# A change to a kernel

A Trainium2 kernel in raw Bass. Each change is traced through the code before it is run; then its result is given, and at the end why.

## The inputs

From the reference program:

~~~python
D_MODEL = 1024
BATCH = 1
SEQ = 2048
DEPTH = 2
HEAD_DIM = 64
BLK = 128
ROPE_THETA = 500000.0
ROT_DIM = HEAD_DIM // 4
EPS = 1e-6
SGU_GROUPS = 8
SGU_WIDTH = SGU_GROUPS * HEAD_DIM
SGU_CHUNK = 128
DIL_GROUPS = ((128, 1), (512, 4), (2048, 16))
DIL_HPG = 4
DIL_HEADS = DIL_HPG * len(DIL_GROUPS)
DIL_WIDTH = DIL_HEADS * HEAD_DIM
SWA_Q_HEADS = 16
SWA_KV_HEADS = 2
SWA_WINDOW = 128
N_GROUPS = 4
EXPERTS_PER_GROUP = 8
N_EXPERTS = N_GROUPS * EXPERTS_PER_GROUP
EXPERT_FF = 256
TOP_K = 2
MOE_BLOCK = 128
N_EVEN = (DEPTH + 1) // 2
N_ODD = DEPTH // 2
IN_EVEN = 2 * SGU_WIDTH + 3 * DIL_WIDTH
OUT_EVEN = SGU_WIDTH + DIL_HPG * HEAD_DIM
EVEN_SPLITS = (SGU_WIDTH, 2 * SGU_WIDTH, 2 * SGU_WIDTH + DIL_WIDTH, 2 * SGU_WIDTH + 2 * DIL_WIDTH)
IN_ODD = (SWA_Q_HEADS + 2 * SWA_KV_HEADS) * HEAD_DIM
OUT_ODD = SWA_Q_HEADS * HEAD_DIM
ODD_SPLITS = (SWA_Q_HEADS * HEAD_DIM, (SWA_Q_HEADS + SWA_KV_HEADS) * HEAD_DIM)
kernel_name = "hybrid_sgu_dilated_swa_sink_hmoe"
~~~

The reference program's inputs, by name, type and shape:

~~~text
x: float32 [1, 2048, 1024]
positions: int32 [1, 2048]
norm_mix: float32 [2, 1024]
norm_ffn: float32 [2, 1024]
w_in_even: float32 [1, 1024, 3328]
w_out_even: float32 [1, 768, 1024]
sgu_norm: float32 [1, 512]
sgu_w: float32 [1, 8, 128, 128]
sgu_b: float32 [1, 8, 128]
qn_dil: float32 [1, 64]
kn_dil: float32 [1, 64]
w_in_odd: float32 [1, 1024, 1280]
w_out_odd: float32 [1, 1024, 1024]
qn_swa: float32 [1, 64]
kn_swa: float32 [1, 64]
sinks: float32 [1, 16]
w_router_g: float32 [2, 1024, 4]
b_router_g: float32 [2, 4]
w_router_e: float32 [2, 4, 1024, 8]
b_router_e: float32 [2, 4, 8]
w_gate: float32 [2, 32, 1024, 256]
w_up: float32 [2, 32, 1024, 256]
w_down: float32 [2, 32, 256, 1024]
~~~

## The kernel

This version passes the check below. Parts that the changes do not touch are left out, as marked.

~~~python
import concourse.bass as bass
from concourse import mybir
from contextlib import ExitStack, contextmanager
import numpy as np
F32 = mybir.dt.float32
F32R = mybir.dt.float32r
BF16 = mybir.dt.bfloat16
I32 = mybir.dt.int32
ACT = mybir.ActivationFunctionType
ALU = mybir.AluOpType
AX = mybir.AxisListType.X
P = 128
T = 2048
D = 1024
DK = D // P
# ... lines 16 to 27 left out
QUAD = 4 * HD
GROUPS, EPG = 4, 8
NE = GROUPS * EPG
FF = 256
NL = GROUPS + NE
# ... lines 33 to 35 left out
class Count:
    def __init__(self, sem, credit=0):
        self.sem, self.credit = sem, credit
class Step:
# ... lines 40 to 42 left out
    def within(self, total):
        return not isinstance(self.n, int) or self.n < total
# ... lines 45 to 51 left out
def until(eng, count, k):
    eng.wait_ge(count.sem, k + count.credit)
def alone(eng, count, k, tick):
    eng.wait_ge(count.sem, k + count.credit)
    eng.sem_inc(tick, 1)
class Chain:
    def __init__(self, eng, sem, tick=None):
        self.eng, self.sem, self.tick = eng, sem, tick
        self.base, self.n = 0, 0
    def link(self, ins):
# ... lines 62 to 64 left out
        if self.tick is not None:
            self.eng.sem_inc(self.tick, 1)
# ... lines 67 to 69 left out
    def meet(self):
        self.eng.wait_ge(self.sem, self.base + self.n)
        if self.tick is not None:
            self.eng.sem_inc(self.tick, 1)
def looped(eng, total, u, tail, step, chain=None, per=0, head=0):
    rounds = (total - tail) // u
# ... lines 76 to 87 left out
    for n in range(rounds * u, total):
        step(Step(n // u, n % u, u))
def rows(ap, n):
# ... lines 91 to 93 left out
    return v[bass.ds(n, 1)].rearrange("a p c -> (a p) c")
class Kernel:
# ... lines 96 to 101 left out
    def phase(self, name):
        sems = []
        with ExitStack() as s:
            def sb(n, shape, dt=F32):
                return s.enter_context(self.nc.sbuf_tensor(f"{name}_{n}", shape, dt))
            def sem(n):
                sems.append(self.nc.alloc_semaphore(name=f"{name}_{n}"))
                return sems[-1]
# ... lines 110 to 112 left out
    def build(self):
        nc = self.nc
        with self.ctx:
# ... lines 116 to 121 left out
            self.expert_w = keep("expert_w", [P, 2, DK * 2 * FF + 2 * D])
            self.where = keep("where", [P, NBMAX], I32)
            self.gates = keep("gates", [P, NBMAX])
            self.ends_i = keep("ends_i", [1, NE + 1], I32)
            self.ps = self.ctx.enter_context(nc.psum_tensor("ps", [P, 4096], F32))
            self.tick = self.ctx.enter_context(nc.semaphore("tick_pool"))
# ... lines 128 to 133 left out
            self.q_d = self.dram("q_d", [T, D])
# ... lines 135 to 140 left out
            self.o1_d = self.dram("o1_d", [T, D])
            self.h_d = [self.dram("h_d", [T, D]), self.out]
            self.hn_d = [self.dram(f"hn{i}_d", [T, D]) for i in range(2)]
# ... lines 144 to 158 left out
            for layer in range(2):
                with nc.sbuf_tensor(f"out_w{layer}", [P, 8 * D], F32) as self.out_w:
                    NK = (6, DK)[layer]
                    self.w_out = self.out_w[:, 0:NK * D].rearrange("p (k n) -> p k n", k=NK)
# ... lines 163 to 168 left out
def setup(K):
    nc, ps = K.nc, K.ps
    with K.phase("s") as (sb, sem, block):
# ... lines 172 to 206 left out
        def _(v):
# ... lines 208 to 214 left out
            own_.link(nc.vector.tensor_tensor(ang[:, :, :], pos[:, :].unsqueeze(2).broadcast_to(shape),
                                              inv[:, :].unsqueeze(1).broadcast_to(shape), ALU.mult))
            magic = 1.5 * 2.0 ** 23
            own_.link(nc.vector.tensor_scalar(turns[:, :, :], ang[:, :, :], float(1 / (2 * np.pi)), magic, ALU.mult, ALU.add))
# ... lines 219 to 221 left out
            for bits in (7, 16, 25, 60):
                part = np.floor(left * 2.0 ** bits) / 2.0 ** bits if bits < 60 else left
                left -= part
                own_.link(nc.vector.scalar_tensor_tensor(rest[:, :, :], turns[:, :, :], -float(part), rest[:, :, :],
                                                         ALU.mult, ALU.add))
            own_.link(nc.vector.tensor_scalar(rest[:, :, :], rest[:, :, :], 3.1415925, -3.1415925, ALU.min, ALU.max))
            nc.vector.scalar_tensor_tensor(ang[:, :, :], rest[:, :, :], -1.0, rest[:, :, :], ALU.mult, ALU.max).then_inc(tab, 1)
        @block.scalar
        def _(a):
            a.wait_ge(tab, 1)
            nc.scalar.activation(table[:, :, 0:HALF], ang[:, :, :], ACT.Sin, scale=-1.0, bias=quarter[:, 0:1]).then_inc(sin_done, 1)
            nc.scalar.activation(table[:, :, HALF:ROT], rest[:, :, :], ACT.Sin).then_inc(sin_done, 1)
def project_in(K, part):
# ... lines 235 to 246 left out
    with K.phase(f"in_{part}") as (sb, sem, block):
        w = sb("w", [P, 2, DK, sum(wd for _, wd in groups)], F32R)
        xt = sb("xt", [P, 2, D])
        hnT = sb("hnT", [P, 2, 2, DK, P], F32R)
        gain = sb("gain", [P, D])
# ... lines 252 to 271 left out
        xn_done, roped = Count(sem("xn_done"), 2), Count(sem("roped"))
        sum_x, rms_x = Count(sem("sum_x"), 1), Count(sem("rms_x"), 2)
        sum_q, rms_q = Count(sem("sum_q")), Count(sem("rms_q"))
        sum_v, rms_v = Count(sem("sum_v")), Count(sem("rms_v"))
        turned, x_high, x_low = Count(sem("turned"), 2), Count(sem("x_high")), Count(sem("x_low"), 1)
        grp, act_out = Count(sem("grp")), Count(sem("act_out"), G)
        stored = Count(sem("stored"), nb)
        vn_done, mixed, gated = Count(sem("vn_done")), Count(sem("mixed")), Count(sem("gated"), 1)
# ... lines 280 to 282 left out
        tp = ps[:, 0:D]
# ... lines 284 to 288 left out
        def _(sp):
            def load(s):
                j, n = s.slot(2), s.n
                alone(sp, turned, n - 1, K.tick_sp)
# ... lines 293 to 296 left out
            def store(s):
                issue(s)
                sp.wait_ge(st, s.n * (16 * stores) + 16 * stores)
                sp.sem_inc(stored.sem, 1)
            def issue(s):
                b, n = s.slot(nb), s.n
                if gating:
                    alone(sp, act_out, n * G + G, K.tick_sp)
                    sp.dma_start(rows(K.v_d, n), val_[:, b, :]).then_inc(st, 16)
                    alone(sp, gated, n + 1, K.tick_sp)
                    sp.dma_start(rows(K.a_d, n), av[:, :]).then_inc(st, 16)
                    return
                alone(sp, roped, n + 1, K.tick_sp)
# ... lines 310 to 313 left out
                for dup in range(2):
                    sp.dma_start(rows(K.k1_d, n).rearrange("p (h d c) -> p h d c", h=2, d=2)[:, :, dup, :],
                                 qk_[:, b, D:D + 2 * HD].rearrange("p (h c) -> p h c", h=2)).then_inc(st, 16)
# ... lines 317 to 326 left out
            sp.sem_inc(stored.sem, stored.credit)
# ... lines 328 to 330 left out
            sp.dma_start(gain[:, :], K.x["norm_mix"][layer:layer + 1].broadcast_to([P, D])).then_inc(par_in, 16)
# ... lines 332 to 355 left out
        def _(a):
# ... lines 357 to 364 left out
            def turn_out(s):
                until(a, turned, s.n + 1)
                nc.scalar.activation(hnT[:, s.slot(2), 0, :, :], tp.rearrange("p (k c) -> p k c", k=DK), ACT.Copy).then_inc(x_high.sem, 1)
            def group_out(s, gi):
# ... lines 369 to 378 left out
                if gating:
                    nc.scalar.activation(val_[:, b, c0 - 2 * SGU:c0 - 2 * SGU + wd], bank(gi), ACT.Copy).then_inc(act_out.sem, 1)
                elif not even and gi == 2:
                    nc.scalar.activation(qk_[:, b, D:D + 2 * HD], bank(gi)[:, 0:2 * HD], ACT.Copy)
                    nc.scalar.activation(val_[:, b, :], bank(gi)[:, 2 * HD:4 * HD], ACT.Copy).then_inc(act_out.sem, 1)
                else:
                    nc.scalar.activation(qk_[:, b, c0:c0 + wd], bank(gi), ACT.Copy).then_inc(act_out.sem, 1)
# ... lines 386 to 394 left out
            a.sem_inc(act_out.sem, act_out.credit)
            a.sem_inc(sum_x.sem, sum_x.credit)
            square(Step(0, 0, 2))
            turn_out(Step(0, 0, 2))
            for _, place, c0, wd, there in pieces:
                a.wait_ge(there, 16)
                nc.scalar.activation(w[:, 0, :, c0:c0 + wd], place, ACT.Copy).then_inc(w_high, 1)
            looped(a, NT, 2, 2, step)
        @block.gpsimd
        def _(g):
            own_ = Chain(g, pool_own, K.tick)
            own_.link(g.memset(power[:, :], -0.5))
            g.sem_inc(rms_x.sem, rms_x.credit)
            def rms(own_, out, total, width, done):
                own_.link(g.tensor_scalar(out, total, 1.0 / width, EPS, ALU.mult, ALU.add))
                g.tensor_tensor(out, out, power[:, 0:1].broadcast_to([P, out.shape[1]]), ALU.pow).then_inc(done.sem, 1)
            def rms_tile(s):
                j = s.slot(2)
                alone(g, sum_x, s.n * 2 + 2, K.tick)
                alone(g, xn_done, s.n - 1, K.tick)
                own_.link(g.tensor_tensor(rx[:, j:j + 1], ssx[:, j, 0:1], ssx[:, j, 1:2], ALU.add))
                rms(own_, rx[:, j:j + 1], rx[:, j:j + 1], D, rms_x)
            def rms_heads(s):
                alone(g, sum_q, s.n + 1, K.tick)
                rms(own_, rq[:, :], ssq[:, :], HD, rms_q)
            def step(s):
                if s.plus(1).within(NT):
                    rms_tile(s.plus(1))
                if gating:
                    alone(g, sum_v, s.n + 1, K.tick)
# ... lines 425 to 428 left out
            if gating:
# ... lines 430 to 432 left out
                g.sem_inc(power_set, 1)
# ... lines 434 to 437 left out
        def _(pe):
# ... lines 439 to 471 left out
            pe.sem_inc(turned.sem, turned.credit)
# ... lines 473 to 482 left out
        def _(v_):
            own_ = Chain(v_, own)
            for c in (xn_done, gated, x_low):
                v_.sem_inc(c.sem, c.credit)
            v_.sem_inc(ready, 1)
            def norm(s):
                j = s.slot(2)
                until(v_, rms_x, s.n + 1)
                nc.vector.scalar_tensor_tensor(xt[:, j, :], xt[:, j, :], rx[:, j:j + 1], gain[:, :], ALU.mult, ALU.mult).then_inc(xn_done.sem, 1)
# ... lines 492 to 496 left out
            def square_heads(s):
                until(v_, act_out, s.n * G + G)
                qk = qk_[:, s.slot(nb), :]
                own_.link(nc.vector.tensor_tensor(sq[:, :], qk, qk, ALU.mult))
                nc.vector.tensor_reduce(ssq[:, :], sq[:, :].rearrange("p (h c) -> p h c", c=HD), AX, ALU.add).then_inc(sum_q.sem, 1)
            def norm_rotate(s):
                heads = qk_[:, s.slot(nb), :].rearrange("p (h c) -> p h c", c=HD)
                until(v_, rms_q, s.n + 1)
                own_.link(nc.vector.tensor_tensor(heads, heads, rq[:, :].unsqueeze(2).broadcast_to([P, NQK, HD]), ALU.mult))
                own_.mark(nc.vector.tensor_tensor(heads[:, 0:NQ, :], heads[:, 0:NQ, :],
                                                  qk_gain[:, 0, :].unsqueeze(1).broadcast_to([P, NQ, HD]), ALU.mult))
                own_.link(nc.vector.tensor_tensor(heads[:, NQ:NQK, :], heads[:, NQ:NQK, :],
                                                  qk_gain[:, 1, :].unsqueeze(1).broadcast_to([P, NQK - NQ, HD]), ALU.mult))
# ... lines 510 to 515 left out
                own_.mark(nc.vector.tensor_tensor(rot[:, 0, :, :], x1, cos, ALU.mult))
                own_.mark(nc.vector.tensor_tensor(rot[:, 1, :, :], x2, sin, ALU.mult))
                own_.mark(nc.vector.tensor_tensor(rot[:, 2, :, :], x2, cos, ALU.mult))
                own_.link(nc.vector.tensor_tensor(rot[:, 3, :, :], x1, sin, ALU.mult))
                own_.mark(nc.vector.tensor_tensor(x1, rot[:, 0, :, :], rot[:, 1, :, :], ALU.subtract))
                own_.link(nc.vector.tensor_tensor(x2, rot[:, 2, :, :], rot[:, 3, :, :], ALU.add))
                v_.sem_inc(roped.sem, 1)
            def v_norm(s):
                until(v_, act_out, s.n * G + 2)
                until(v_, stored, s.n)
                own_.link(nc.vector.tensor_tensor(av[:, :], v[:, :], v[:, :], ALU.mult))
                nc.vector.tensor_reduce(ssv[:, :], av[:, :], AX, ALU.add).then_inc(sum_v.sem, 1)
                until(v_, rms_v, s.n + 1)
                nc.vector.scalar_tensor_tensor(v[:, :], v[:, :], rv[:, 0:1], v_gain[:, :], ALU.mult, ALU.mult).then_inc(vn_done.sem, 1)
            def gate(s):
                until(v_, mixed, s.n + 1)
                own_.link(nc.vector.tensor_tensor(av[:, :].rearrange("p (c d) -> p c d", c=SG),
                                                  mix.rearrange("p (c d) -> p c d", c=SG),
                                                  bsT[:, :].unsqueeze(2).broadcast_to([P, SG, HD]), ALU.add))
                nc.vector.tensor_tensor(av[:, :], av[:, :], u[:, :], ALU.mult).then_inc(gated.sem, 1)
# ... lines 536 to 565 left out
def attend(K, layer):
# ... lines 567 to 570 left out
    U = 6
# ... lines 572 to 582 left out
    QW = QUAD if even else D
# ... lines 584 to 589 left out
    with K.phase(f"att{layer}") as (sb, sem, block):
# ... lines 591 to 605 left out
        summed, oT_out, back, o_out = (sem(n) for n in ("summed", "oT_out", "back", "o_out"))
# ... lines 607 to 618 left out
        def _(sp):
# ... lines 620 to 622 left out
            for c, (g, dil, r, b) in enumerate(blocks):
# ... lines 624 to 628 left out
                if c >= R:
                    sp.wait_ge(summed, (c - R + 2) * JS)
# ... lines 631 to 646 left out
        def _(pe):
# ... lines 648 to 681 left out
            def weigh(n):
# ... lines 683 to 696 left out
                last.then_inc(summed, 1)
# ... lines 698 to 719 left out
        def _(a):
            def turn_out(n):
# ... lines 722 to 725 left out
                if even:
                    nc.scalar.activation(T_[:, :, slot, :], tp, ACT.Copy).then_inc(turned_out, 1)
                    return
                if j == 0:
                    nc.scalar.activation(kT[:, :, slot, :], tk, ACT.Copy)
                nc.scalar.activation(qT[:, :, n % 2, :], tq, ACT.Copy).then_inc(turned_out, 1)
            def exps(n):
# ... lines 733 to 736 left out
                for h in range(4):
                    a.wait_ge(lowered, 4 * n + h + 1)
                    shift = outs[:, n % U, QUAD + h:QUAD + h + 1] if even else negm[:, n % U, h:h + 1]
                    total = outs[:, n % U, QUAD + 4 + h:QUAD + 5 + h] if even else den[:, n % U, h:h + 1]
                    nc.scalar.activation(probs[:, n % 2, h, cols], low[:, n % L, h, cols], ACT.Exp, bias=shift, scale=-1.0,
                                         accum_out=total).then_inc(exped, 1)
            def probs_out(n):
                a.wait_ge(p_turned[1], n + 1)
                if n >= 2:
                    a.wait_ge(summed, n - 1)
                s = slice(halves(n)[0], halves(n)[-1] + 1)
                at = lambda t: t.rearrange("p (h s) c -> p h s c", s=2)[:, :, s, :]
                nc.scalar.activation(at(probsT[:, n % 2, 4:8, :]), at(pp[:, 4:8, :]), ACT.Copy).then_inc(p_out[1], 1)
# ... lines 750 to 759 left out
        def _(v_):
            own_ = Chain(v_, own)
            if not even:
                v_.wait_ge(sinks_in, 16)
                own_.link(nc.vector.tensor_scalar(sinks[:, :], sinks[:, :], -1.0, None, ALU.mult))
                own_.link(nc.vector.tensor_copy(low[:, :, :, 2 * P], sinks[:, :].rearrange("p (j h) -> p j h", h=4)))
            def lower(n):
# ... lines 767 to 775 left out
                for h in range(4):
# ... lines 777 to 780 left out
                    nc.vector.tensor_tensor_reduce(low[:, n % L, h, cols], sc[:, h % 2, h // 2, cols], mask, -SCALE, start,
                                                   ALU.add, ALU.min, least).then_inc(lowered, 1)
            def probs_out(n):
                v_.wait_ge(p_turned[0], n + 1)
                if n >= 2:
                    v_.wait_ge(summed, n - 1)
# ... lines 787 to 789 left out
            def sum_out(n):
                v_.wait_ge(summed, n + 1)
# ... lines 792 to 794 left out
            def out(n):
# ... lines 796 to 804 left out
                nc.vector.tensor_tensor(outs[:, n % U, :].rearrange("p (h c) -> p h c", h=4),
                                        op.rearrange("p (h c) -> p h c", h=4),
                                        rden[:, n % U, :].unsqueeze(2).broadcast_to([P, 4, HD]), ALU.mult).then_inc(o_out, 1)
# ... lines 808 to 817 left out
def project_out(K, layer):
# ... lines 819 to 823 left out
    with K.phase(f"out{layer}") as (sb, sem, block):
        ht = sb("ht", [P, 2, D])
        w = sb("w", [P, 2, NK, D], F32R)
# ... lines 827 to 829 left out
        h2 = sb("h2", [P, 2, D])
        hn = sb("hn", [P, 2, D])
        hnT = sb("hnT", [P, DK, P])
        junk = sb("junk", [P, D], BF16)
        gain = sb("gain", [P, D])
# ... lines 835 to 839 left out
        if even:
            m, dm, wt, wd, ds = (sb(n, [P, s, 4]) for n, s in (("m", 1), ("dm", 3), ("wt", 3), ("wd", 3), ("ds", 1)))
# ... lines 842 to 844 left out
        joined, diffed, weighed = Count(sem("joined")), Count(sem("diffed")), Count(sem("weighed"))
        w_high, w_low = sem("w_high"), sem("w_low")
        c_turned, c_high, c_low = Count(sem("c_turned")), Count(sem("c_high")), Count(sem("c_low"), 2)
        n_turned, n_out = Count(sem("n_turned")), Count(sem("n_out"))
        proj, added, sum_x, rms_x = Count(sem("proj")), Count(sem("added"), 2), Count(sem("sum_x"), 1), Count(sem("rms_x"))
        normed, routed, logged = Count(sem("normed")), Count(sem("routed")), Count(sem("logged"), 1)
        st, stored, st_lg, lg_stored = sem("st"), Count(sem("stored"), 2), sem("st_lg"), Count(sem("lg_stored"), 2)
        cp = ps[:, 0:NK * P]
        np_ = ps[:, 1024:2048]
        yp = ps[:, 2048:3072]
        rp = ps[:, 3072:3072 + NL]
        @block.sync
        def _(sp):
            sp.wait_ge(ready, 1)
            sp.dma_start(gain[:, :], K.x["norm_ffn"][layer:layer + 1].broadcast_to([P, D])).then_inc(par_in, 16)
# ... lines 860 to 865 left out
            sp.dma_start(br[:, GROUPS:NL], K.x["b_router_e"][layer:layer + 1].rearrange("a g e -> a (g e)").broadcast_to([P, NE])).then_inc(par_in, 16)
            def load_h(s):
                j, n = s.slot(2), s.n
                alone(sp, added, n - 1, K.tick_sp)
                src = K.x["x"].rearrange("a t c -> (a t) c") if even else K.h_d[0]
                sp.dma_start(ht[:, j, :], rows(src, n)).then_inc(h_in[j], 16)
            def load(s):
                j, n = s.slot(2), s.n
                if not isinstance(n, int) or n >= 2:
                    alone(sp, c_turned, n - 1, K.tick_sp)
# ... lines 876 to 880 left out
            def step(s):
# ... lines 882 to 884 left out
                alone(sp, added, n + 1, K.tick_sp)
# ... lines 886 to 888 left out
                alone(sp, normed, n + 1, K.tick_sp)
                sp.dma_start(rows(K.hn_d[layer], n), hn[:, j, :]).then_inc(st, 16)
                sp.wait_ge(st, n * 32 + 32)
                sp.sem_inc(stored.sem, 1)
                if not isinstance(n, int) or n >= 2:
                    store_lg(s.plus(-2))
            def store_lg(s):
                alone(sp, logged, s.n + 1, K.tick_sp)
                sp.dma_start(rows(K.lg_d[layer], s.n), lg[:, s.slot(2), :]).then_inc(st_lg, 16)
                sp.wait_ge(st_lg, s.n * 16 + 16)
                sp.sem_inc(lg_stored.sem, 1)
            for c in (stored, lg_stored):
                sp.sem_inc(c.sem, c.credit)
# ... lines 902 to 918 left out
        def _(pe):
# ... lines 920 to 936 left out
            def project(s):
                until(pe, c_high, s.n + 1)
                until(pe, added, s.n)
                for half in range(2):
                    for a, b in ((0, 0), (0, 1), (1, 0)):
                        if half == 0 and a == 1:
                            until(pe, c_low, s.n + 1)
                        for k in range(NK):
                            last = nc.tensor.matmul(yp[:, 512 * half:512 * (half + 1)], catT[:, s.slot(2), a, k, :],
# ... lines 946 to 978 left out
        def _(a):
# ... lines 980 to 985 left out
            for half in range(2):
                at = slice(512 * half, 512 * (half + 1))
                nc.scalar.activation(w[:, 0, :, at], K.w_out[:, :, at], ACT.Copy).then_inc(w_high, 1)
            def cat_out(s):
# ... lines 990 to 992 left out
                nc.scalar.activation(catT[:, s.slot(2), 0, :, :], cp.rearrange("p (k c) -> p k c", k=NK), ACT.Copy).then_inc(c_high.sem, 1)
            a.sem_inc(sum_x.sem, sum_x.credit)
# ... lines 995 to 1005 left out
        def _(g):
            own_ = Chain(g, pool_own)
            own_.link(g.memset(power[:, :], -0.5))
            def step(s):
                j = s.slot(2)
                alone(g, sum_x, s.n + 1, K.tick)
                own_.link(g.tensor_scalar(rs[:, j:j + 1], ss[:, j:j + 1], 1.0 / D, EPS, ALU.mult, ALU.add))
# ... lines 1013 to 1015 left out
        def _(v_):
            own_ = Chain(v_, own)
            for c in (c_low, added, logged):
                v_.sem_inc(c.sem, c.credit)
            v_.sem_inc(ready, 1)
            def join(s):
# ... lines 1022 to 1030 left out
                own_.link(nc.vector.tensor_tensor(wd[:, :, :], wt[:, :, :], dd, ALU.mult))
                own_.link(nc.vector.tensor_tensor(ds[:, 0, :], wd[:, 0, :], wd[:, 1, :], ALU.add))
                own_.link(nc.vector.tensor_tensor(ds[:, 0, :], ds[:, 0, :], wd[:, 2, :], ALU.add))
                own_.link(nc.vector.reciprocal(ds[:, 0, :], ds[:, 0, :]))
                own_.link(nc.vector.tensor_tensor(wd[:, :, :], wt[:, :, :], ds[:, :, :].broadcast_to([P, 3, 4]), ALU.mult))
                for g in range(3):
                    own_.mark(nc.vector.tensor_tensor(part[:, g, :].rearrange("p (h c) -> p h c", h=4),
                                                      ot[:, j, g, 0:QUAD].rearrange("p (h c) -> p h c", h=4),
                                                      wd[:, g, :].unsqueeze(2).broadcast_to([P, 4, HD]), ALU.mult))
                own_.meet()
                own_.link(nc.vector.tensor_tensor(part[:, 0, :], part[:, 0, :], part[:, 1, :], ALU.add))
                nc.vector.tensor_tensor(cat[:, j, SGU:SGU + QUAD], part[:, 0, :], part[:, 2, :], ALU.add).then_inc(joined.sem, 1)
# ... lines 1043 to 1050 left out
            def add(s):
                j = s.slot(2)
                v_.wait_ge(h_in[j], s.turn(2) * 16 + 16)
                until(v_, proj, s.n + 1)
                until(v_, stored, s.n - 1)
                nc.vector.tensor_tensor(h2[:, j, :], yp, ht[:, j, :], ALU.add).then_inc(added.sem, 1)
            def norm(s):
                j = s.slot(2)
                until(v_, rms_x, s.n + 1)
                nc.vector.scalar_tensor_tensor(hn[:, j, :], h2[:, j, :], rs[:, j:j + 1], gain[:, :], ALU.mult, ALU.mult).then_inc(normed.sem, 1)
            def log(s):
# ... lines 1062 to 1064 left out
                nc.vector.tensor_tensor(lg[:, j, :], rp, br[:, :], ALU.add).then_inc(logged.sem, 1)
            def step(s):
# ... lines 1067 to 1070 left out
                add(s)
# ... lines 1072 to 1101 left out
def load_expert(K, sp, layer, e, slot, until_free=lambda n: None):
    nc = K.nc
    for n, name in enumerate(("w_gate", "w_up")):
        until_free(n)
        src = K.x[name][layer].rearrange("e (p k) f -> e p (k f)", k=DK)
        src = src[e] if isinstance(e, int) else src[bass.ds(e, 1)].rearrange("a p f -> (a p) f")
# ... lines 1108 to 1111 left out
    src = src[e] if isinstance(e, int) else src[bass.ds(e, 1)].rearrange("a p n -> (a p) n")
    sp.dma_start(K.expert_w[:, slot, DK * 2 * FF:], src).then_inc(K.expert_in[layer][slot], 16)
def route(K, layer):
    nc, ps = K.nc, K.ps
    with K.phase(f"route{layer}") as (sb, sem, block):
        lg = sb("lg", [P, NT, NL])
        iota4, iota32 = sb("iota4", [P, GROUPS]), sb("iota32", [P, NE])
        iota_i = sb("iota_i", [P, NE], I32)
        gm, gi, gs = sb("gm", [P, NT]), sb("gi", [P, NT]), sb("gs", [P, NT])
        gx, gone = sb("gx", [P, NT, GROUPS]), sb("gone", [P, NT, GROUPS])
        le, cand = sb("le", [P, NT, NE]), sb("cand", [P, NT, NE])
        one = sb("one", [P, 2, NT, NE])
        both = sb("both", [P, NT, NE], BF16)
        best = sb("best", [P, 2, NT])
        rank, base = sb("rank", [P, NT, NE]), sb("base", [P, NT, NE])
        e2, gate = sb("e2", [P, NT]), sb("gate", [P, 2, NT])
        count, blocks, ends, zero = (sb(n, [P, NE]) for n in ("count", "blocks", "ends", "zero"))
        count_i = sb("count_i", [P, NE], I32)
# ... lines 1130 to 1142 left out
        wide4, wide32 = [P, NT, GROUPS], [P, NT, NE]
        pre = ps[:, 0:NT * NE].rearrange("p (n e) -> p n e", n=NT)
        tot = ps[:, 512:512 + NT * NE].rearrange("p (n e) -> p n e", n=NT)
# ... lines 1146 to 1149 left out
        def _(g):
            g.iota(iota_i[:, :], pattern=[[1, NE]], base=0, channel_multiplier=0).then_inc(made, 1)
# ... lines 1152 to 1161 left out
        def _(pe):
            pe.wait_ge(both_done, 1)
            flat = both[:, :, :].rearrange("p n e -> p (n e)")
            nc.tensor.matmul(ps[:, 0:NT * NE], K.before[:, :], flat, start=True, stop=True)
            nc.tensor.matmul(ps[:, 512:512 + NT * NE], K.onesb[:, :], flat, start=True, stop=True).then_inc(counted, 1)
# ... lines 1167 to 1171 left out
        def _(v):
# ... lines 1173 to 1186 left out
            def bc(t, wide):
                return t.unsqueeze(2).broadcast_to(wide)
            do(V.tensor_reduce(gm[:, :], lgg, AX, ALU.max))
            do(V.tensor_tensor(gx[:, :, :], lgg, bc(gm[:, :], wide4), ALU.is_lt))
            do(V.scalar_tensor_tensor(gx[:, :, :], gx[:, :, :], BIG, i4, ALU.mult, ALU.add))
            do(V.tensor_reduce(gi[:, :], gx[:, :, :], AX, ALU.min))
            do(V.tensor_tensor(gone[:, :, :], i4, bc(gi[:, :], wide4), ALU.is_equal))
            V.tensor_tensor(gx[:, :, :], lgg, bc(gm[:, :], wide4), ALU.subtract).then_inc(exp_in, 1)
            turned_ = le[:, :, :].rearrange("p n (e g) -> p n e g", g=GROUPS)
            for g in range(GROUPS):
                own_.mark(V.tensor_copy(turned_[:, :, :, g], lg[:, :, GROUPS + g * EPG:GROUPS + (g + 1) * EPG]))
            own_.meet()
            leg = le[:, :, :].rearrange("p n (e g) -> p n e g", g=GROUPS)
            go = gone[:, :, :].unsqueeze(2).broadcast_to([P, NT, EPG, GROUPS])
            do(V.tensor_tensor(leg, leg, go, ALU.mult))
            do(V.tensor_scalar(gone[:, :, :], gone[:, :, :], -NEG, NEG, ALU.mult, ALU.add))
            do(V.tensor_tensor(leg, leg, go, ALU.add))
            for k in range(2):
                do(V.tensor_reduce(best[:, k, :], le[:, :, :], AX, ALU.max))
                do(V.tensor_tensor(cand[:, :, :], le[:, :, :], bc(best[:, k, :], wide32), ALU.is_lt))
                do(V.scalar_tensor_tensor(cand[:, :, :], cand[:, :, :], BIG, i32, ALU.mult, ALU.add))
                do(V.tensor_reduce(gi[:, :], cand[:, :, :], AX, ALU.min))
                do(V.tensor_tensor(one[:, k, :, :], i32, bc(gi[:, :], wide32), ALU.is_equal))
                if k == 0:
                    do(V.scalar_tensor_tensor(le[:, :, :], one[:, 0, :, :], 2 * NEG, le[:, :, :], ALU.mult, ALU.add))
            V.tensor_tensor(both[:, :, :], one[:, 0, :, :], one[:, 1, :, :], ALU.add).then_inc(both_done, 1)
            V.tensor_tensor(e2[:, :], best[:, 1, :], best[:, 0, :], ALU.subtract).then_inc(exp_in, 1)
            v.wait_ge(exp_out, 2)
            do(V.tensor_reduce(gs[:, :], gx[:, :, :], AX, ALU.add))
            do(V.tensor_scalar(best[:, 0, :], e2[:, :], 1.0, None, ALU.add))
            do(V.tensor_tensor(gs[:, :], gs[:, :], best[:, 0, :], ALU.mult))
            do(V.reciprocal(gate[:, 0, :], gs[:, :]))
            do(V.tensor_tensor(gate[:, 1, :], gate[:, 0, :], e2[:, :], ALU.mult))
            v.wait_ge(counted, 1)
            do(V.memset(base[:, 0, :], 0.0))
            for n in range(1, NT):
                do(V.tensor_tensor(base[:, n, :], base[:, n - 1, :], tot[:, n - 1, :], ALU.add))
            do(V.tensor_tensor(count[:, :], base[:, NT - 1, :], tot[:, NT - 1, :], ALU.add))
            do(V.tensor_tensor(rank[:, :, :], base[:, :, :], pre, ALU.add))
            do(V.tensor_scalar(count_i[:, :], count[:, :], float(P - 1), None, ALU.add))
            do(V.tensor_scalar(count_i[:, :], count_i[:, :], 7, None, ALU.arith_shift_right))
            do(V.tensor_scalar(blocks[:, :], count_i[:, :], 1.0, None, ALU.max))
            do(V.tensor_tensor_scan(ends[:, :], blocks[:, :], zero[:, :], 0.0, ALU.add, ALU.add))
            do(V.memset(K.ends_i[:, 0:1], 0))
            do(V.tensor_copy(K.ends_i[:, 1:NE + 1], ends[0:1, :]))
            do(V.tensor_tensor(ends[:, :], ends[:, :], blocks[:, :], ALU.subtract))
            do(V.scalar_tensor_tensor(rank[:, :, :], ends[:, :].unsqueeze(1).broadcast_to(wide32), float(P), rank[:, :, :],
                                      ALU.mult, ALU.add))
            for k in range(2):
                do(V.tensor_tensor(one[:, k, :, :], one[:, k, :, :], rank[:, :, :], ALU.mult))
                do(V.tensor_reduce(place[:, k, :], one[:, k, :, :], AX, ALU.add))
            do(V.tensor_copy(place_i[:, :, :], place[:, :, :]))
            do(V.tensor_scalar(low_i[:, :, :], place_i[:, :, :], P - 1, None, ALU.bitwise_and))
            do(V.tensor_scalar(high_i[:, :, :], place_i[:, :, :], 7, None, ALU.arith_shift_right))
            do(V.tensor_copy(low[:, :, :], low_i[:, :, :]))
            do(V.tensor_copy(high[:, :, :], high_i[:, :, :]))
            lows, highs, gates = (t[:, :, :].rearrange("p k n -> p (k n)") for t in (low, high, gate))
            rows_, blocks_ = [P, 2 * NT, P], [P, 2 * NT, NBMAX]
            own_.mark(V.tensor_tensor(at_row[:, :, :], iota_row[:, :].unsqueeze(1).broadcast_to(rows_),
                                      lows.unsqueeze(2).broadcast_to(rows_), ALU.is_equal))
            do(V.tensor_tensor(at_block[:, :, 0, :], iota_row[:, 0:NBMAX].unsqueeze(1).broadcast_to(blocks_),
                               highs.unsqueeze(2).broadcast_to(blocks_), ALU.is_equal))
            for k in range(2):
                at = slice(k * NT, (k + 1) * NT)
                own_.mark(V.tensor_tensor(at_block[:, at, 1, :], at_block[:, at, 0, :],
                                          token_f[:, :].unsqueeze(2).broadcast_to([P, NT, NBMAX]), ALU.mult))
            do(V.tensor_tensor(at_block[:, :, 2, :], at_block[:, :, 0, :], gates.unsqueeze(2).broadcast_to(blocks_), ALU.mult))
            v.sem_inc(placed, 1)
            v.wait_ge(gathered, 1)
            do(V.tensor_copy(found[:, :, :], table))
            own_.mark(V.tensor_copy(K.gates[:, :], found[:, 2, :]))
            do(V.tensor_scalar(found[:, 0, :], found[:, 0, :], -1.0, 1.0, ALU.mult, ALU.add))
            do(V.scalar_tensor_tensor(K.where[:, :], found[:, 0, :], spare[:, 0:1], found[:, 1, :], ALU.mult, ALU.add))
def experts(K, layer):
    nc, ps = K.nc, K.ps
    GU, EW = DK * 2 * FF, DK * 2 * FF + 2 * D
    PIECE = 1024
    GU_PIECES, PIECES = GU // PIECE, EW // PIECE
    with K.phase(f"moe{layer}") as (sb, sem, block):
        xg = sb("xg", [P, D])
# ... lines 1267 to 1273 stand in the diff
        gathered_s, scattered_s = sem("gathered"), sem("scattered")
        acc_in, at_set = sem("acc_in"), sem("at_set")
        cleared, who_set = sem("cleared"), Count(sem("who_set"))
        x_turned, x_high, x_low = Count(sem("x_turned")), Count(sem("x_high")), Count(sem("x_low"))
# ... lines 1278 to 1284 stand in the diff
        yp = ps[:, 2048:2048 + D]
        lim = dict(min_val=1, max_val=64)
        def end_of(eng, at):
            src = K.ends_i[0:1, at:at + 1] if isinstance(at, int) else K.ends_i[0:1, bass.ds(at, 1)]
            return eng.value_load(src, **lim)
        def in_turn(eng, first_block, block):
            def pair(i, is_first, is_last):
                for j in range(2):
                    e = i * 2 + j
                    m0 = 0 if is_first and j == 0 else end_of(eng, e)
                    first_block(i, j, m0, not (is_first and j == 0), not (is_last and j == 1))
                    end = end_of(eng, e + 1)
                    with eng.If(end > m0 + 1):
                        with eng.Fori(m0 + 1, end) as m:
                            block(m, j)
            pair(0, True, False)
            with eng.Fori(1, NE // 2 - 1) as i:
                pair(i, False, False)
            pair(NE // 2 - 1, False, True)
        @block.sync
        def _(sp):
            def load(i, j):
                load_expert(K, sp, layer, j * EPG + i, j % 2, lambda n: alone(
                    sp, w_low, i * (GROUPS * PIECES) + ((j - 2) * PIECES + (n + 1) * PIECES // 3), K.tick_sp))
            for j in range(2, GROUPS):
                load(0, j)
            with sp.Fori(1, EPG) as i:
                for j in range(GROUPS):
                    load(i, j)
            if layer == 0:
                sp.wait_ge(w_low.sem, NE * PIECES)
                sp.dma_start(K.w_in_odd, K.x["w_in_odd"].rearrange("a (p k) n -> p (a k) n", k=DK)).then_inc(K.weights_in[5], 16)
        @block.gpsimd
        def _(g):
            def column(m):
                return K.where[:, m:m + 1] if isinstance(m, int) else K.where[:, bass.ds(m, 1)]
            def gather(m):
                g.indirect_dma_start(xg[:, :], None, K.hn_d[layer], bass.IndirectOffsetOnAxis(ap=who[:, :], axis=0),
                                     bounds_check=T - 1, oob_is_err=False).then_inc(gathered_s, 16)
# ... lines 1324 to 1337 stand in the diff
            g.tensor_copy(at[:, :], column(0)).then_inc(at_set, 1)
            g.wait_ge(cleared, 2)
            until(g, who_set, 1)
            gather(0)
            g.dma_start(where[:, :], K.where[:, 0:1]).then_inc(scattered_s, 16)
            g.wait_ge(at_set, 1)
            fetch(0)
            for m in (1, 2):
                until(g, x_turned, m)
                g.tensor_copy(who[:, :], column(m)).then_inc(who_set.sem, 1)
                until(g, who_set, m + 1)
                gather(m)
            def step(m):
                alone(g, x_turned, m + 2, K.tick)
# ... lines 1352 to 1364 stand in the diff
                fetch(m)
# ... lines 1366 to 1377 stand in the diff
            g.wait_ge(gathered_s, total * 16 + 32)
            g.sem_inc(K.tick, 1)
            g.wait_ge(scattered_s, total * 16 + 16)
            g.sem_inc(K.tick, 1)
        @block.tensor
        def _(pe):
            def product(out, left, right, K_):
                for n, (a, b) in enumerate(((0, 0), (0, 1), (1, 0))):
                    for k in range(K_):
                        last = nc.tensor.matmul(out, left[:, a, k, :], right(b, k), start=(n == 0 and k == 0),
                                                stop=(n == 2 and k == K_ - 1))
                return last
            def turn_x(m):
                pe.wait_ge(gathered_s, m * 16 + 16)
                src = xg[:, :].rearrange("p (c k) -> p k c", k=DK)
                for k in range(DK):
                    last = nc.tensor.transpose(xp[:, k * P:(k + 1) * P], src[:, k, :], K.ident[:, :])
                last.then_inc(x_turned.sem, 1)
            def raise_(m, j):
                wgu = parts[:, j, :, 0:GU].rearrange("p h (s k f) -> p h k s f", s=2, k=DK)
                until(pe, x_low, m + 1)
                until(pe, hid_done, m)
                product(gup, xT, lambda h, k: wgu[:, h, k, :, :], DK).then_inc(up.sem, 1)
            def turn_hid(m):
                until(pe, hid_done, m + 1)
                src = hid[:, :].rearrange("p (c k) -> p k c", k=2)
                for k in range(2):
                    last = nc.tensor.transpose(hp[:, k * P:(k + 1) * P], src[:, k, :], K.ident[:, :])
                last.then_inc(h_turned.sem, 1)
# ... lines 1407 to 1413 stand in the diff
                last.then_inc(down.sem, 1)
            def first_block(i, j, m, behind, ahead):
                if behind:
                    turn_hid(m - 1)
                pe.wait_ge(w_low.sem, i * (2 * PIECES) + j * PIECES + GU_PIECES)
                raise_(m, j)
                turn_x(m + 1)
                if behind:
                    lower(m - 1, 1 - j)
                pe.wait_ge(w_low.sem, i * (2 * PIECES) + (j + 1) * PIECES)
                pe.sem_inc(K.tick_pe, 1)
            def block_(m, j):
                turn_hid(m - 1)
                raise_(m, j)
                turn_x(m + 1)
                lower(m - 1, j)
            turn_x(0)
            in_turn(pe, first_block, block_)
            total = end_of(pe, NE)
            turn_hid(total - 1)
# ... lines 1434 to 1440 stand in the diff
                    nc.scalar.activation(parts[:, j, 0, at], K.expert_w[:, j, at], ACT.Copy).then_inc(w_high.sem, 1)
            def x_out(m):
                until(a, x_turned, m + 1)
                nc.scalar.activation(xT[:, 0, :, :], xp.rearrange("p (k c) -> p k c", k=DK), ACT.Copy).then_inc(x_high.sem, 1)
# ... lines 1445 to 1454 stand in the diff
                    a.wait_ge(K.expert_in[layer][nj], ni * 48 + 48)
                    if behind:
                        until(a, up, m)
# ... lines 1458 to 1479 stand in the diff
                    v.wait_ge(w_high.sem, i * (2 * PIECES) + (j * PIECES + n + 1))
                    nc.vector.tensor_tensor(parts[:, j, 1, at], K.expert_w[:, j, at], parts[:, j, 0, at].bitcast(F32),
                                            ALU.subtract).then_inc(w_low.sem, 1)
            def x_out(m):
                until(v, x_high, m + 1)
                nc.vector.tensor_tensor(xT[:, 1, :, :], xp.rearrange("p (k c) -> p k c", k=DK), xT[:, 0, :, :].bitcast(F32),
                                        ALU.subtract).then_inc(x_low.sem, 1)
            def hid_out(m):
                until(v, h_turned, m + 1)
                hpk = hp.rearrange("p (k c) -> p k c", k=2)
# ... lines 1490 to 1495 stand in the diff
            def first_block(i, j, m, behind, ahead):
                ni, nj = i + j, 1 - j
                if ahead:
                    split(ni, nj, range(GU_PIECES // 2))
                if behind:
                    hid_out(m - 1)
                if ahead:
# ... lines 1503 to 1518 stand in the diff
def kernel(**inputs):
    import concourse.bacc as bacc
    from concourse.bass_utils import run_bass_kernel_spmd
    nc = bacc.Bacc("TRN2", target_bir_lowering=False, num_devices=1)
    arrays, ins = {}, {}
    for name in NAMES:
        a = np.ascontiguousarray(inputs[name])
        arrays[f"in_{name}"] = a
        ins[name] = nc.dram_tensor(f"in_{name}", a.shape, mybir.dt.from_np(a.dtype), kind="ExternalInput").ap()
    out = nc.dram_tensor("out", (T, D), F32, kind="ExternalOutput").ap()
    Kernel(nc, ins, out).build()
    r = run_bass_kernel_spmd(nc, [arrays], core_ids=[0])
    return r.results[0]["out"].reshape(1, T, D)
~~~

## The check

Each version is built for the chip and then run in the instruction-level simulator with its race detector on. The run must end, and the outputs must be finite and agree with the reference within bounds. A version can fail by a data race, a semaphore race, a deadlock, NaN or inf, wrong values, a read of memory that it has not written, or a refusal by the build. The simulator fills memory that was never written with NaN and refuses most reads of bytes that still belong to an earlier tile. The race detector takes semaphore waits and drains, with what follows from them, as order. Queue order serves between TensorE's matmuls and transposes, except in the row-tile case below; on another engine it does not order a compute instruction's write after an earlier compute instruction's read, whatever the distance. It also counts as data races, when nothing orders them, two engines on one PSUM bank and 32-partition quadrant, reads included; two matmuls from different row tiles of one tiling mode into one bank and quadrant; and two Pool instructions in which different Q7 cores both read or both write the same 16 partitions, the cores being counted from each operand's start partition. A wait on an engine's compute instruction covers its earlier compute instructions. Most reads of SBUF or PSUM bytes last written under another tensor's name are refused, padding included.

## Change 1, to the kernel above

~~~diff
--- before.py
+++ after.py
@@ -1267,7 +1267,6 @@
         xT = sb("xT", [P, 2, DK, P], F32R)
         silu, hid = sb("silu", [P, FF]), sb("hid", [P, FF])
         hidT = sb("hidT", [P, 2, 2, P], F32R)
-        y = sb("y", [P, D])
         acc, z = sb("acc", [P, D]), sb("z", [P, D])
         who, at, where = (sb(n, [P, 1], I32) for n in ("who", "at", "where"))
         parts = sb("parts", [P, 2, 2, EW], F32R)
@@ -1278,7 +1277,7 @@
         w_high, w_low = Count(sem("w_high")), Count(sem("w_low"))
         up, act_done, hid_done = Count(sem("up")), Count(sem("act_done")), Count(sem("hid_done"), 1)
         h_turned, h_high, h_low, down = Count(sem("h_turned")), Count(sem("h_high")), Count(sem("h_low")), Count(sem("down"))
-        y_out, summed = Count(sem("y_out"), 1), Count(sem("summed"), 1)
+        summed, free = Count(sem("summed"), 1), sem("free")
         gup = ps[:, 0:2 * FF]
         xp = ps[:, 512:512 + D]
         hp = ps[:, 1536:1536 + 2 * P]
@@ -1324,14 +1323,10 @@
             def fetch(m):
                 g.indirect_dma_start(acc[:, :], None, K.h_d[layer], bass.IndirectOffsetOnAxis(ap=at[:, :], axis=0),
                                      bounds_check=T - 1, oob_is_err=False).then_inc(acc_in, 16)
-            def add(m):
-                alone(g, y_out, m + 1, K.tick)
-                g.tensor_tensor(z[:, :], acc[:, :], y[:, :], ALU.add).then_inc(summed.sem, 1)
+            def scatter(m):
                 alone(g, summed, m + 1, K.tick)
-            def scatter(m):
                 g.indirect_dma_start(K.h_d[layer], bass.IndirectOffsetOnAxis(ap=where[:, :], axis=0), z[:, :], None,
                                      bounds_check=T - 1, oob_is_err=False).then_inc(scattered_s, 16)
-            g.sem_inc(summed.sem, summed.credit)
             g.memset(xg[:, :], 0.0).then_inc(cleared, 1)
             g.memset(acc[:, :], 0.0).then_inc(cleared, 1)
             g.tensor_copy(who[:, :], column(0)).then_inc(who_set.sem, 1)
@@ -1352,13 +1347,13 @@
                 g.tensor_copy(who[:, :], column(m + 2)).then_inc(who_set.sem, 1)
                 alone(g, who_set, m + 3, K.tick)
                 gather(m + 2)
+                g.wait_ge(scattered_s, m * 16)
+                g.sem_inc(K.tick, 1)
+                g.sem_inc(free, 1)
                 g.wait_ge(acc_in, m * 16)
-                g.sem_inc(K.tick, 1)
-                g.wait_ge(scattered_s, m * 16)
                 g.sem_inc(K.tick, 1)
                 g.tensor_copy(where[:, :], column(m - 1)).then_inc(at_set, 1)
                 g.tensor_copy(at[:, :], column(m)).then_inc(at_set, 1)
-                add(m - 1)
                 g.wait_ge(at_set, m * 2 + 1)
                 g.sem_inc(K.tick, 1)
                 scatter(m - 1)
@@ -1366,12 +1361,10 @@
             total = end_of(g, NE)
             with g.Fori(1, total) as m:
                 step(m)
-            g.wait_ge(acc_in, total * 16)
-            g.sem_inc(K.tick, 1)
             g.wait_ge(scattered_s, total * 16)
             g.sem_inc(K.tick, 1)
+            g.sem_inc(free, 1)
             g.tensor_copy(where[:, :], column(total - 1)).then_inc(at_set, 1)
-            add(total - 1)
             g.wait_ge(at_set, total * 2)
             g.sem_inc(K.tick, 1)
             scatter(total - 1)
@@ -1407,7 +1400,7 @@
             def lower(m, j):
                 wd = parts[:, j, :, GU:EW].rearrange("p h (k n) -> p h k n", k=2)
                 until(pe, h_low, m + 1)
-                until(pe, y_out, m)
+                until(pe, summed, m)
                 for half in range(2):
                     last = product(yp[:, 512 * half:512 * (half + 1)], hidT,
                                    lambda h, k: wd[:, h, k, 512 * half:512 * (half + 1)], 2)
@@ -1434,7 +1427,6 @@
             lower(total - 1, 1)
         @block.scalar
         def _(a):
-            a.sem_inc(y_out.sem, y_out.credit)
             def split(i, j, pieces):
                 for n in pieces:
                     at = slice(n * PIECE, (n + 1) * PIECE)
@@ -1445,10 +1437,6 @@
             def act(m):
                 until(a, up, m + 1)
                 nc.scalar.activation(silu[:, :], gup[:, 0:FF], ACT.Silu).then_inc(act_done.sem, 1)
-            def y_scaled(m):
-                until(a, down, m + 1)
-                until(a, summed, m)
-                nc.scalar.activation(y[:, :], yp, ACT.Copy, scale=K.gates[:, bass.ds(m, 1)]).then_inc(y_out.sem, 1)
             def first_block(i, j, m, behind, ahead):
                 ni, nj = i + j, 1 - j
                 if ahead:
@@ -1458,22 +1446,21 @@
                     split(ni, nj, range(GU_PIECES))
                 act(m)
                 x_out(m + 1)
-                if behind:
-                    y_scaled(m - 1)
                 if ahead:
+                    if behind:
+                        until(a, down, m)
                     split(ni, nj, range(GU_PIECES, PIECES))
             def block_(m, j):
                 act(m)
                 x_out(m + 1)
-                y_scaled(m - 1)
             a.wait_ge(K.expert_in[layer][0], 48)
             split(0, 0, range(PIECES))
             x_out(0)
             in_turn(a, first_block, block_)
-            y_scaled(end_of(a, NE) - 1)
         @block.vector
         def _(v):
-            v.sem_inc(hid_done.sem, hid_done.credit)
+            for c in (hid_done, summed):
+                v.sem_inc(c.sem, c.credit)
             def split(i, j, pieces):
                 for n in pieces:
                     at = slice(n * PIECE, (n + 1) * PIECE)
@@ -1490,6 +1477,11 @@
                 nc.vector.tensor_copy(hidT[:, 0, :, :], hpk).then_inc(h_high.sem, 1)
                 until(v, h_high, m + 1)
                 nc.vector.tensor_tensor(hidT[:, 1, :, :], hpk, hidT[:, 0, :, :].bitcast(F32), ALU.subtract).then_inc(h_low.sem, 1)
+            def add(m):
+                until(v, down, m + 1)
+                v.wait_ge(acc_in, m * 16 + 16)
+                v.wait_ge(free, m + 1)
+                nc.vector.scalar_tensor_tensor(z[:, :], yp, K.gates[:, bass.ds(m, 1)], acc[:, :], ALU.mult, ALU.add).then_inc(summed.sem, 1)
             def hidden(m):
                 until(v, act_done, m + 1)
                 nc.vector.tensor_tensor(hid[:, :], silu[:, :], gup[:, FF:2 * FF], ALU.mult).then_inc(hid_done.sem, 1)
@@ -1503,16 +1495,21 @@
                     split(ni, nj, range(GU_PIECES // 2, GU_PIECES))
                 hidden(m)
                 x_out(m + 1)
+                if behind:
+                    add(m - 1)
                 if ahead:
                     split(ni, nj, range(GU_PIECES, PIECES))
             def block_(m, j):
                 hid_out(m - 1)
                 hidden(m)
                 x_out(m + 1)
+                add(m - 1)
             split(0, 0, range(PIECES))
             x_out(0)
             in_turn(v, first_block, block_)
-            hid_out(end_of(v, NE) - 1)
+            total = end_of(v, NE)
+            hid_out(total - 1)
+            add(total - 1)
 NAMES = ["x", "positions", "norm_mix", "norm_ffn", "w_in_even", "w_out_even", "sgu_norm", "sgu_w", "sgu_b",
          "qn_dil", "kn_dil", "w_in_odd", "w_out_odd", "qn_swa", "kn_swa", "sinks", "w_router_g", "b_router_g",
          "w_router_e", "b_router_e", "w_gate", "w_up", "w_down"]
~~~

### Trace

1. The diff, hunk by hunk.
- SBUF tile `y` [P, D] goes.
- `y_out` goes. `summed` keeps credit 1, and a plain semaphore `free` arrives.
- Pool loses `add` and the credit of `summed`. `scatter(m)` now begins with `alone(g, summed, m + 1, K.tick)`.
- Pool `step`: the wait on `scattered_s` moves ahead of the one on `acc_in`, with `free` +1 between.
- Pool tail: the `acc_in` wait and `add` go, and a `free` increment arrives.
- PE `lower` waits on `summed` instead of `y_out`.
- Scalar loses `y_scaled` and gains `until(a, down, m)` before the late pieces of `split`.
- Vector gains the credit of `summed` and `add(m)`, which reads `yp` (banks 4 and 5), `K.gates` and `acc` and writes `z`. It is called in both block bodies and once after the loops.

2. Is the new operand set legal? `scalar_tensor_tensor(z, yp, K.gates[:, ds(m,1)], acc, mult, add)` has one PSUM tensor input, one SBUF tensor input, a [P,1] fp32 pointer scalar and an SBUF output, all on 128 partitions. The Trainium skill's PSUM page allows one PSUM tensor input to a VectorE instruction and excludes pointer scalars from the count. `yp` spans two banks, as it does in `project_out`'s `tensor_tensor(h2, yp, ht)`. The scalar column has a register offset; the removed ACTIVATE used the same AP as its scale. The Trainium skill does not say whether a builder treats a VectorE pointer scalar differently, so a small doubt stays. Space only shrinks.

3. Counts of `summed`. Vector adds 1 at its start, and `add(m)` adds 1, so `add(m)` leaves m+2. `scatter(0)` waits for 0+1+1=2, which is after `add(0)`. `lower(0)` waits for 1, the credit; `lower(1)` waits for 2, so `add(0)` has read banks 4 and 5. For total=40, `lower(39)` waits for 40, left by `add(38)`. Only Vector increments this semaphore, so no other increment can meet the wait. PE writes and Vector reads of `yp` alternate through `down` and `summed`.

4. Can `add` overwrite `z` while a scatter still reads it? `scattered_s` gets 16 from the initial load of `where`, then 16 per scatter. Pool step 1 waits for 16 and sets `free`=1, and `add(0)` waits for 1. Step 2 waits for 32, so scatter 0 is complete; `free`=2 admits `add(1)`. Step m waits for 16m, which covers scatters up to m-2, and `add(m-1)` needs `free` m. After the loop, `scattered_s`=16*total covers scatter total-2 and makes `free`=total for `add(total-1)`. The increment stands behind the wait in Pool's sequencer stream. A semaphore wait there happens on the issuing sequencer, so the order holds.

5. Is `acc` filled for each add, and preserved until read? `fetch(0)` gives 16, and `fetch(m)` in step m gives 16(m+1). `add(m)` waits for `m * 16 + 16`, exactly fetch m. `fetch(m+1)` is issued only after `scatter(m)`, hence after `summed` m+2. Could a later fetch's partial increments fill that wait? No: it cannot be issued before the add has finished. The DMA page of the Trainium skill warns about two DMAs in flight on one semaphore; here there is never more than one fetch. Rows out of bounds keep the zeros of the `memset` or older finite data. Pool waits `cleared` 2 before `fetch(0)`, and `acc_in` carries that order to Vector.

6. Index tiles. `where` is overwritten in step m after `scattered_s` 16m, so scatter m-2 has finished reading it. `at` is overwritten after `acc_in` 16m, the completion of fetch m-1; both waits precede both copies in the new order too. `at_set`: 1 at first, +2 per step, so step m needs one more than 2m before its fetch and finds 2m+1. In the tail it is 2(total-1)+1+1 = 2*total, matching the wait. The DRAM order of scatter m-1 against fetch m has the same instructions and waits as before; route's `(e g)` layout interleaves groups, and both choices of a token lie in one group, so its two blocks are at least four apart.

7. Waits lost with `y_scaled` on Scalar. The call waited for `down` m, which guarded the down-projection pieces of `parts[:, 1-j]` read by `lower(m-1, 1-j)`. The replacement `until(a, down, m)` stands before `split(ni, nj, range(GU_PIECES, PIECES))`; `lower(m-1)` raises `down` to m. At the very first block `behind` is false and no `lower` has run. Vector writes the low halves after its own `add(m-1)` and `w_high`. In the last first block `ahead` is false, and nothing is written. The gate/up pieces still wait for `up` m.

8. Did `silu`, `xT` or `xp` depend on the removed calls? `act(m+1)` waits for `up` m+2; `raise_(m+1)` waited for `hid_done` after `hidden(m)`, so `silu` is free. `x_out(m+1)` waits for `turn_x(m+1)`, behind `raise_(m)` on PE, so `xT` has been read. `turn_x(m+1)` writes `xp` after `raise_(m)` waited for `x_low` m+1, when both readers are done. Similarly `hidT` is protected because `turn_hid(m)` follows `lower(m-1)` on PE. These edges need neither `y_out` nor Pool's add.

9. Does the new Vector wait close a cycle? In block m, Vector does `hid_out(m-1)`, `hidden(m)`, `x_out(m+1)`, then `add(m-1)`. PE does `turn_hid(m-1)`, `raise_(m)`, `turn_x(m+1)`, `lower(m-1)`; the last needs `h_low` m and `summed` of `add(m-2)`, both earlier on Vector. Pool step m needs `turn_x(m+1)` and then releases `free` m before it waits for anything from `add(m-1)`. `fetch(m-1)` was issued in step m-1. In a first block PE's wait for all PIECES of the next expert's predecessor comes after `lower`, and those pieces were split before this block. Scalar's late pieces wait only for `down` m, and Vector's only for those. At m=total-1, `turn_x(total)` has gather total from step total-2. In the tail Pool frees `add(total-1)` before `scatter(total-1)` waits. Nothing circles.

10. End of phase: is any DMA left unobserved now that Pool's tail drops `acc_in`? Vector's last `add` waits for 16*total, and Pool's last scatter waits for that add. `scattered_s` is still waited at 16*total+16. `free` ends at total, the value the last add waits for.

11. Values: z = yp*gate + acc matches copy-with-scale followed by an add, in fp32. `K.gates` was written in the route phase, `yp` by `lower` with full start/stop groups, and each name is written before its first read. The riskiest access is the overwrite of `z` against the DMA read of scatter m-1; `v.wait_ge(free, m + 1)` behind Pool's `scattered_s` wait closes it. The residual doubt is the register-held pointer scalar in step 2. The forecast is a pass.

Verdict before the run: it passes the check (chance of passing: 88 in 100).

### Result

The version passed the check. It also gave the right result on a Trainium2 chip.

## Why change 1 passed

A near version failed with a data race:

~~~text
RaceCondition: Single-core race (core 0)
WRITE(moe0_parts) without proper synchronization with prior op READ(moe0_parts) which is PE instruction #5202, but this WRITE is only synchronized with PE instructions through #5197.
Prior Instruction I-7907 :  PE Matmult out=[dt.float32@ps_set+2048:[[4096, 128], [1, 512]]] in=[dt.float32r@moe0_parts_set+4096:[[24576, 128], [1, 512]], dt.float32r@moe0_hidT_set+256:[[512, 128], [1, 128]]] start_tensor_calc=False stop_tensor_calc=False tile_size=(128, 128) tile_position=(0, 0) 
[cut]
~~~

From that version to this one:

~~~diff
--- before.py
+++ after.py
@@ -1448,4 +1448,6 @@
                 x_out(m + 1)
                 if ahead:
+                    if behind:
+                        until(a, down, m)
                     split(ni, nj, range(GU_PIECES, PIECES))
             def block_(m, j):
~~~

The easiest place to break is the down-projection part of the expert weights. `y_scaled(m - 1)` did more than scale: its wait on `down` also kept Scalar from overwriting `parts` while PE still read it. In `first_block`, Scalar's remaining waits reach only `x_turned`, raised by `turn_x(m + 1)`. PE issues that before `lower(m - 1, 1 - j)`, which reads the half that Scalar refills with `split(ni, nj, range(GU_PIECES, PIECES))`. `until(a, down, m)` closes this: `down` reaches m only on the last matmul of `lower(m - 1)`. Vector is covered by `add(m - 1)`, which waits for the same count.

The near version lacked exactly those two lines. Its message names a PE read at `moe0_parts_set+4096`, which is slot 0, high half, offset `GU` = 4096. With `hidT_set+256` and `ps_set+2048` it is the fifth matmul of `lower`. The writer is not named; likely it is Scalar's piece 4, elements 4096 to 5119. #5197 lies five before #5202, so it is likely the last transpose of `turn_x`. The deciding rule comes from the check and the message: a write needs a wait that covers the earlier read on another engine, and `x_turned` comes before that read.

`z` and `acc` hold through `free` and `acc_in`.

The trace in hindsight. The forecast was right. Step 7 decided it: it listed what the removed `y_scaled` call had guarded, found `until(a, down, m)` before the late pieces, and checked that `lower(m-1)` raises `down` to m. The near version fails on just that edge. Steps 3 to 6 recount correctly: `summed` m+2 after `add(m)`, `free` m, `acc_in` 16(m+1) and `at_set` 2*total. The doubt in step 2 about the register-held pointer scalar on Vector is settled by the build and by the right result on the chip. Step 11 ranked `z` as the riskiest access; its guard holds, but the near run exposed the `parts` edge of step 7.

To carry over. When a removed instruction carried a wait, list every later write on that engine which the wait also ordered, and check that a remaining wait is raised after the last read of those bytes, not merely by an earlier instruction on the reader's queue.
